# A change to a kernel

A Trainium2 kernel in raw Bass for eight cores. Each change is traced through the code before it is run; then its result is given, and at the end why.

## The inputs

From the reference program:

~~~python
D_MODEL = 1024
BATCH = 8
SEQ = 2048
DEPTH = 1
N_HEADS = 8
HEAD_DIM = 128
ATTN_WIDTH = N_HEADS * HEAD_DIM
CONV_WIDTH = D_MODEL
CONV_K = 3
MOBA_BLOCK = 256
MOBA_TOPK = 3
QUERY_CHUNK = 64
D_FF = 2816
LN_EPS = 1e-5
ALPHA = (2.0 * DEPTH) ** 0.25
BETA = (8.0 * DEPTH) ** -0.25
SPLITS = (ATTN_WIDTH, 2 * ATTN_WIDTH, 3 * ATTN_WIDTH,
          3 * ATTN_WIDTH + CONV_WIDTH, 3 * ATTN_WIDTH + 2 * CONV_WIDTH,
          3 * ATTN_WIDTH + 3 * CONV_WIDTH)
PROJ_COLS = 3 * ATTN_WIDTH + 3 * CONV_WIDTH + 2 * D_MODEL
def setup_inputs(seed: int = 0) -> dict:
    key = jax.random.key(seed)
    ks = jax.random.split(key, 20)
    nrm = jax.random.normal
    L = DEPTH
    x = nrm(ks[0], (BATCH, SEQ, D_MODEL), jnp.float32)
    ffn1_w_up = nrm(ks[1], (L, D_MODEL, 2 * D_FF), jnp.float32) * D_MODEL ** -0.5
    ffn1_w_down = nrm(ks[2], (L, D_FF, D_MODEL), jnp.float32) * (D_FF ** -0.5 * BETA)
    ln1_g = 1.0 + 0.02 * nrm(ks[3], (L, D_MODEL), jnp.float32)
    ln1_b = 0.02 * nrm(ks[4], (L, D_MODEL), jnp.float32)
    col_scale = jnp.ones((PROJ_COLS,), jnp.float32).at[2 * ATTN_WIDTH:3 * ATTN_WIDTH].set(BETA)
    w_in = nrm(ks[5], (L, D_MODEL, PROJ_COLS), jnp.float32) * D_MODEL ** -0.5 * col_scale
    b_gate = 0.1 * nrm(ks[6], (L, 2 * D_MODEL), jnp.float32)
    conv_w = nrm(ks[7], (L, CONV_K, CONV_WIDTH), jnp.float32) * CONV_K ** -0.5
    conv_b = 0.02 * nrm(ks[8], (L, CONV_WIDTH), jnp.float32)
    w_proj_attn = nrm(ks[9], (L, ATTN_WIDTH, D_MODEL), jnp.float32) * ATTN_WIDTH ** -0.5
    w_proj_conv = nrm(ks[10], (L, CONV_WIDTH, D_MODEL), jnp.float32) * CONV_WIDTH ** -0.5
    w_out = nrm(ks[11], (L, D_MODEL, D_MODEL), jnp.float32) * (D_MODEL ** -0.5 * BETA)
    ln2_g = 1.0 + 0.02 * nrm(ks[12], (L, D_MODEL), jnp.float32)
    ln2_b = 0.02 * nrm(ks[13], (L, D_MODEL), jnp.float32)
    ffn2_w_up = nrm(ks[14], (L, D_MODEL, 2 * D_FF), jnp.float32) * D_MODEL ** -0.5
    ffn2_w_down = nrm(ks[15], (L, D_FF, D_MODEL), jnp.float32) * (D_FF ** -0.5 * BETA)
    ln3_g = 1.0 + 0.02 * nrm(ks[16], (L, D_MODEL), jnp.float32)
    ln3_b = 0.02 * nrm(ks[17], (L, D_MODEL), jnp.float32)
    return {"x": x, "ffn1_w_up": ffn1_w_up, "ffn1_w_down": ffn1_w_down,
            "ln1_g": ln1_g, "ln1_b": ln1_b, "w_in": w_in, "b_gate": b_gate,
            "conv_w": conv_w, "conv_b": conv_b, "w_proj_attn": w_proj_attn,
            "w_proj_conv": w_proj_conv, "w_out": w_out, "ln2_g": ln2_g, "ln2_b": ln2_b,
            "ffn2_w_up": ffn2_w_up, "ffn2_w_down": ffn2_w_down,
            "ln3_g": ln3_g, "ln3_b": ln3_b}
~~~

## The kernel

This version passes the check below. Parts that the changes do not touch are left out, as marked.

~~~python
from contextlib import ExitStack
import numpy as np
import concourse.bass as bass
import concourse.mybir as mybir
from concourse.bass_utils import run_bass_kernel_spmd
F32 = mybir.dt.float32
BF16 = mybir.dt.bfloat16
ALU = mybir.AluOpType
AF = mybir.ActivationFunctionType
AX = mybir.AxisListType
D = 1024
S = 2048
T = 512
NT = S // T
DFF = 2816
NJ = DFF // 128
NH = 8
ALPHA = 2.0 ** 0.25
LN_EPS = 1e-5
EPS_S = LN_EPS / (ALPHA * ALPHA)
C_FFN = 0.5 / ALPHA
C_MIX = 1.0 / ALPHA
# ... lines 23 to 40 left out
    kind = unit[0]
    if kind == "U":
        _, t, w, j, u = unit
        b0 = (2 * j + u) * 8
        return "U%d" % w, range(b0, b0 + 8)
    if kind == "D":
        _, t, w, n = unit
        return "D%d" % w, range(n * 22, n * 22 + 22)
    if kind in ("K", "Q", "W"):
# ... lines 50 to 53 left out
        _, t, c, p = unit
        return "C", range((3 * c + p) * 8, (3 * c + p) * 8 + 8)
    if kind in ("GA", "PP"):
# ... lines 57 to 63 left out
def pack_weights(inp):
# ... lines 65 to 68 left out
    def group(stage, b0, W, col0, nk):
        for k in range(nk):
            put(stage, b0 + k, W[k * 128:(k + 1) * 128, col0:col0 + 128])
# ... lines 72 to 87 left out
    for c in range(8):
# ... lines 89 to 91 left out
        for u in range(2):
            group("GP", 8 * GP_POS["GA", c, u], w_in, 6144 + 1024 * u + c * 128, 8)
            W = inp["w_proj_attn" if u == 0 else "w_proj_conv"][0]
# ... lines 95 to 103 left out
    return np.ascontiguousarray(np.concatenate(parts, axis=1))
NV = 96
V_LN = [(0, 8), (16, 24), (32, 40)]
V_BG = 48
V_CW = (64, 72, 80)
V_CB = 88
NCST = 256 + 64
def pack_cst():
# ... lines 112 to 116 left out
    pb = np.zeros((2, 4, 8), np.float32)
    for ti in range(2):
        for sub in range(4):
            blk = 2 * (ti + 2) + sub // 2
            pb[ti, sub, blk] = -NEG
# ... lines 122 to 129 stand in the diff
    return 4 * t + s + 1
def row_pieces(t, s):
# ... lines 132 to 145 stand in the diff
def turns_of(t, s):
    n = row_chunks(t, s)
    return [range(c, min(c + 8, n)) for c in range(0, n, 8)]
# ... lines 149 to 158 stand in the diff
    for i in sorted(pieces):
        out += pieces[i]
    return out
HELD = 4
def mixed(convs, ups):
    out = []
    convs, ups = list(convs), list(ups)
    step = max(1, len(ups) // max(1, len(convs)))
# ... lines 167 to 182 left out
def stage_rows(t):
    rows = rows_of(t)
    fill = fill_of(t)
    weight = [22 if u[0] == "D" else 0 if u[0][0] == "L" else 8 for u in fill]
    total = sum(weight)
# ... lines 188 to 227 stand in the diff
        if t >= 2:
# ... lines 229 to 234 stand in the diff
        gp = [(k, t, c, u) for (k, c, u) in GP_ORDER]
        tail = []
        for x in last:
            tail += x + [gp.pop(0)]
        if t < 3:
            gp = with_norm(gp, t + 1, 0, 0, 2)
        out += tail + gp
# ... lines 242 to 248 stand in the diff
PANEL_NO = {}
PANEL_END = {}
# ... lines 251 to 258 left out
class Signals:
# ... lines 260 to 264 left out
    def sig(self, name, *key):
        self.count[name] += 1
        self.values[(name,) + key] = self.count[name]
        return self.handle[name], 1
# ... lines 269 to 272 left out
    def at(self, name, *key):
        if self.known is None:
# ... lines 275 to 281 stand in the diff
def build_program(table):
    nc = bass.Bass("TRN2", target_bir_lowering=False)
    xT = nc.dram_tensor("xT", [D, S], F32, kind="ExternalInput").ap()
    wpk = nc.dram_tensor("wpk", [PANELS * 128 * 2048], F32, kind="ExternalInput").ap()
    vecd = nc.dram_tensor("vec", [128, NV], F32, kind="ExternalInput").ap()
# ... lines 287 to 291 left out
    with ExitStack() as es:
        def sb(name, shape, dt):
            return es.enter_context(nc.sbuf_tensor(name, shape, dt))
# ... lines 295 to 301 stand in the diff
        qa = sb("qa", [128, NH, T], BF16)
# ... lines 303 to 309 stand in the diff
        ub = [sb("ub%d" % i, [128, T + 2], F32) for i in range(2)]
        sh = sb("sh", [128, T], F32)
        sa = sb("sa", [128, T], F32)
        uhalo = sb("uhalo", [128, 8, 2], F32)
        vec = sb("vecs", [128, NV], F32)
        hb = sb("hb", [128, 16], F32)
        past = sb("past", [128, 2, 4, 8], F32)
        identb = sb("identb", [128, 128], BF16)
# ... lines 318 to 323 left out
        ksum = sb("ksum", [128, NH, 8], F32)
        kmT = sb("kmT", [128, NH, 8], BF16)
        bm = [sb("bm%d" % i, [128, 8], F32) for i in range(2)]
# ... lines 327 to 339 stand in the diff
            base = xf3 if t == 3 and li > 0 else xf
            return base[:, c * T:(c + 1) * T]
        def back(t, c):
            return xf3[:, c * T:(c + 1) * T] if t == 3 else hF[:, 8 + 2 * c:10 + 2 * c, :].rearrange("p a s -> p (a s)").bitcast(F32)
# ... lines 344 to 347 left out
        def merged(t, c):
            return hF[:, c, :] if t < 3 else xb[0][:, c, :]
# ... lines 350 to 354 left out
        bank_of = {}
        freed_by = {}
        def take_bank(key, b, *freed):
            before = freed_by.get(b, ())
            freed_by[b] = freed
            bank_of[key] = b
            return b, before
# ... lines 362 to 368 stand in the diff
                return take_bank(key, b, *freed)
            def open_bank(before):
                for f in before:
                    e.wait_ge(*at(*f))
            here = {"panel": -1}
            def weight(unit, i):
                blk = blocks_of(unit)[1][i]
# ... lines 376 to 380 left out
            def group(unit, b, rhs, first=None):
                _, blocks = blocks_of(unit)
                last = len(blocks) - 1
                for i in range(len(blocks)):
                    gi, w, c0 = weight(unit, i)
                    if first:
                        first(i)
                    ins = e.matmul(pbk[b][:, :], lhsT=w[:, c0:c0 + 128], rhs=rhs(i), start=(i == 0), stop=(i == last))
                    if i == last:
                        ins.then_inc(*sig("mm", *unit))
                    if PANEL_END[gi] == (unit, i):
                        if i < last:
                            ins.then_inc(*sig("mm", "panel", gi))
                            panel_freed[gi] = ("mm", "panel", gi)
                        else:
                            panel_freed[gi] = ("mm",) + unit
            def up(t, w, j, u):
                unit = ("U", t, w, j, u)
# ... lines 399 to 405 stand in the diff
                if j == 0 and u == 0:
                    if w == 1 and t == 0:
                        def first(k):
                            if k % 2 == 0:
                                e.wait_ge(*at("xbq%d" % (k // 2)))
                    elif w == 1:
                        e.wait_ge(*at("xbl%d" % t))
                    else:
                        def first(k):
                            e.wait_ge(*at("xbn", t, 1, k))
                group(unit, b, lambda k: xb[t % 2][:, k, :], first)
            def down(t, w, n):
# ... lines 418 to 426 stand in the diff
                    b, before = any_bank(("LM", t, li, m), ("lnd", t, li, "mean" if m == 0 else "var"))
                    open_bank(before)
                    e.wait_ge(*at("acc", t, li, 7, m))
                    e.matmul(pbk[b][:, :], lhsT=onesf[:], rhs=a, start=True, stop=True).then_inc(*sig("mm", "LM", t, li, m))
            def keys(t, h):
                unit = ("K", t, h)
                b, before = any_bank(unit, ("kt", t, h), ("ks", t, h))
                open_bank(before)
                def first(k):
                    if h == 0:
                        e.wait_ge(*at("xbn", t, 0, k))
# ... lines 438 to 457 left out
            def gate_scores(t):
# ... lines 459 to 463 left out
                for sub in range(4):
                    for h in range(NH):
                        j = sub * 8 + h
                        ins = e.matmul(pbk[b][:, j * 8:(j + 1) * 8], lhsT=qa[:, h, sub * 128:(sub + 1) * 128],
                                       rhs=kmT[:, h, :], start=True, stop=True)
                ins.then_inc(*sig("mm", "GS", t))
            def scores(t, h, s, half):
                if (h, s, half) == (0, 0, 0):
                    e.wait_ge(*at("qv", t, NH - 1))
                    e.wait_ge(*at("kt", t, NH - 1))
                    if t == 0:
# ... lines 475 to 489 stand in the diff
                    else:
                        e.matmul(pbk[b][:, 0:n], lhsT=q, rhs=kt(h)[:, k0:k0 + n], start=True, stop=False, skip_group_check=True)
                        e.matmul(pbk[b][:, n - 128:n], lhsT=identb[:], rhs=trineg[:], start=False, stop=True,
                                 skip_group_check=True).then_inc(*sig("mm", *key))
            def turn(t, h, s, half):
                chunks = turns_of(t, s)[half]
# ... lines 496 to 525 stand in the diff
                open_bank(before)
                group(unit, b, lambda k: xb[t % 2][:, k, :])
            def gate(t, c, u):
                unit = ("GA", t, c, u)
                b, before = any_bank(unit, ("sga", t, c, u))
                open_bank(before)
                group(unit, b, lambda k: xb[t % 2][:, k, :])
            def project(t, c, u):
# ... lines 534 to 549 stand in the diff
                if kind == "U":
                    up(*x[1:])
                elif kind == "D":
# ... lines 553 to 559 left out
                elif kind == "V":
                    values(*x[1:])
# ... lines 562 to 581 stand in the diff
                    gate(*x[1:])
                elif kind == "PP":
# ... lines 584 to 587 left out
        def _(e):
# ... lines 589 to 592 left out
            def up_gate(t, w, j):
                i = j % 3
                e.wait_ge(*at("mm", "U", t, w, j, 0))
# ... lines 596 to 602 stand in the diff
            def square(kind, t, w, n):
                _, li = stat_after((kind, t, w))
# ... lines 605 to 609 left out
            def norm_scale(t, li):
                _, a2 = accs(t, li)
                e.wait_ge(*at("lnd", t, li, "var"))
                e.activation(out=a2, in_=a2, func=AF.Ln, bias=epst[:, 0:1], scale=1.0).then_inc(*sig("rstd", t, li, 0))
                e.wait_ge(*at("rstd", t, li, 0))
                e.activation(out=a2, in_=a2, func=AF.Exp, scale=-0.5).then_inc(*sig("rstd", t, li, 1))
            def norm_out(t, li, c):
# ... lines 617 to 625 stand in the diff
            def keys(t, h):
                e.wait_ge(*at("mm", "K", t, h))
# ... lines 628 to 635 stand in the diff
                e.wait_ge(*at("bias", t, h, s))
# ... lines 637 to 657 stand in the diff
                    e.wait_ge(*at("mm", "C", t, c, 0))
                    wait_free("sh")
                    free["sh"] = ("ub", t, c)
                    e.copy(out=sh[:], in_=pbk[bank_of["C", t, c, 0]][:, :]).then_inc(*sig("cvh", t, c))
                elif p == 1:
                    wait_free(("ub", c % 2))
# ... lines 664 to 686 left out
            for x in PLAN:
# ... lines 688 to 690 left out
                elif kind == "D":
                    square("D", x[1], x[2], x[3])
                elif kind == "W":
# ... lines 694 to 701 stand in the diff
                    values(*x[1:3])
                elif kind == "EX":
                    exps(*x[1:])
# ... lines 705 to 711 stand in the diff
                    gate(*x[1:])
        @block.vector
        def _(e):
# ... lines 715 to 729 stand in the diff
                    return
                e.wait_ge(*at("sq", t, li, n))
                if n == 1:
                    e.tensor_tensor(out=a2, in0=sq(0)[:], in1=sq(1)[:], op=ALU.add).then_inc(*sig("acc", t, li, 1, 1))
# ... lines 734 to 736 left out
            def resid(kind, t, w, n):
                _, li = stat_after((kind, t, w))
                a1, _ = accs(t, li)
                x = old = xfc(t, li, n)
                if kind == "W":
                    key, coef = ("W", t, n), 0.5 * C_MIX
                    old = back(t, n)
                    e.wait_ge(*at("mm", *key))
                    e.wait_ge(*at("rl%d" % n, t))
# ... lines 746 to 752 stand in the diff
                                       op1=ALU.add).then_inc(*sig("resid", kind, t, w, n))
                e.wait_ge(*at("resid", kind, t, w, n))
                if n == 1:
                    e.tensor_tensor(out=a1, in0=xfc(t, li, 0), in1=x, op=ALU.add).then_inc(*sig("acc", t, li, 1, 0))
# ... lines 757 to 767 left out
                e.tensor_scalar(out=a1, in0=pbk[bank_of["LM", t, li, 0]][:, :], scalar1=1.0 / D, scalar2=None,
                                op0=ALU.mult).then_inc(*sig("lnd", t, li, "mean"))
# ... lines 770 to 773 left out
                e.scalar_tensor_tensor(out=a2, in0=pbk[bank_of["LM", t, li, 1]][:, :], scalar=1.0 / D, in1=a2,
                                       op0=ALU.mult, op1=ALU.subtract).then_inc(*sig("lnd", t, li, "var"))
# ... lines 776 to 785 left out
                e.tensor_tensor(out=x, in0=x, in1=a2, op=ALU.mult).then_inc(*sig("xhat", t, li, c, 0))
                e.wait_ge(*at("xhat", t, li, c, 0))
                e.tensor_tensor(out=x, in0=x, in1=a1, op=ALU.add).then_inc(*sig("xhat", t, li, c, 1))
            def keys(t, h):
                e.wait_ge(*at("kt", t, h))
                e.tensor_reduce(out=ksum[:, h, 2 * t:2 * t + 2],
                                in_=pbk[bank_of["K", t, h]][:, :].rearrange("p (a b) -> p a b", a=2),
                                axis=AX.X, op=ALU.add).then_inc(*sig("ks", t, h))
            def key_means(t):
                e.wait_ge(*at("ks", t, NH - 1))
                if t == 0:
                    e.wait_ge(*at("setup", "km"))
                e.tensor_scalar(out=kmT[:, :, 2 * t:2 * t + 2], in0=ksum[:, :, 2 * t:2 * t + 2], scalar1=1.0 / 256.0,
                                scalar2=None, op0=ALU.mult).then_inc(*sig("km", t))
            def queries(t, h):
                e.wait_ge(*at("mm", "Q", t, h))
                e.tensor_scalar(out=qa[:, h, :], in0=pbk[bank_of["Q", t, h]][:, :], scalar1=SCALE, scalar2=None,
# ... lines 803 to 810 stand in the diff
                    e.wait_ge(*at("pastl"))
                e.tensor_tensor(out=Gm[:].rearrange("p (a h b) -> p a h b", h=8, b=8),
                                in0=pbk[bank_of["GS", t]][:, 0:256].rearrange("p (a h b) -> p a h b", h=8, b=8),
                                in1=past[:, t - 2, :, :].unsqueeze(2).to_broadcast([128, 4, 8, 8]),
                                op=ALU.add).then_inc(*sig("gsel", t, "Gm"))
                e.wait_ge(*at("gsel", t, "Gm"))
                for j in range(32):
                    e.max(out=top8[:, j, :], in_=Gm[:, j * 8:(j + 1) * 8]).then_inc(*sig("gsel", t, "top", j))
                e.wait_ge(*at("gsel", t, "top", 31))
                e.tensor_tensor(out=blkb[:], in0=Gm[:].rearrange("p (a b) -> p a b", b=8),
                                in1=top8[:, :, 3:4].to_broadcast([128, 32, 8]), op=ALU.is_ge).then_inc(*sig("gsel", t, "sel"))
                e.wait_ge(*at("gsel", t, "sel"))
# ... lines 823 to 866 stand in the diff
                                negate=True).then_inc(*sig("negm", t, h, s, 1))
# ... lines 868 to 892 stand in the diff
                    e.wait_ge(*at("mm", "C", t, c, 1))
                    e.wait_ge(*at("cvh", t, c))
# ... lines 895 to 918 left out
                    e.tensor_tensor(out=merged(t, c), in0=tb[(2 * c) % 4][:], in1=g[:], op=ALU.add).then_inc(*sig("mrg", t, c))
            e.wait_ge(*at("vecl"))
            e.tensor_scalar(out=hb[:], in0=vec[:, V_BG:V_BG + 16], scalar1=0.5, scalar2=None, op0=ALU.mult).then_inc(*sig("cons", "hb"))
            for x in PLAN:
# ... lines 923 to 942 left out
                    values(*x[1:3])
                elif kind == "GS":
# ... lines 945 to 952 stand in the diff
                    conv(*x[1:])
                elif kind == "PP":
                    project(*x[1:])
        @block.gpsimd
        def _(e):
# ... lines 958 to 965 left out
            def load_xb(t):
                if t >= 2:
                    e.wait_ge(*at("mm", "U", t - 2, 2, NJ - 1, 1))
                e.dma_start(out=xb[t % 2][:], in_=xTv[:, :, t * T:(t + 1) * T]).then_inc(*landed("xbl%d" % t))
            for q in range(4):
                if q == 0:
                    feed(0)
                e.dma_start(out=xb[0][:, 2 * q:2 * q + 2, :], in_=xTv[:, 2 * q:2 * q + 2, 0:T]).then_inc(*landed("xbq%d" % q))
            e.memset(onesf[:], 1.0).then_inc(*sig("setup", "ones"))
# ... lines 975 to 980 stand in the diff
            e.dma_start(out=trineg[:], in_=cstd[:, 128:256]).then_inc(*landed("tril"))
            for gi in range(NSLOT, len(PANEL_FEED)):
# ... lines 983 to 1033 left out
    _, table = build_program(None)
# ... lines 1035 to 1040 left out
    B = x.shape[0]
    wp = pack_weights(inputs)
    vec = pack_vec(inputs)
# ... lines 1044 to 1053 left out
~~~

## The check

Each version is built for the chip and then run in the instruction-level simulator with its race detector on. The run must end, and the outputs must be finite and agree with the reference within bounds. A version can fail by a data race, a semaphore race, a deadlock, NaN or inf, wrong values, a read of memory that it has not written, or a refusal by the build. The simulator fills memory that was never written with NaN and refuses most reads of bytes that still belong to an earlier tile.

## Change 1, to the kernel above

~~~diff
--- before.py
+++ after.py
@@ -122,8 +122,8 @@
             pb[ti, sub, blk + 1:] = NEG
     c[:, 256:320] = pb.reshape(1, 64)
     return c
-def tanh_form(t, w):
-    return (t, w) not in ((0, 1), (3, 2))
+def tanh_form(t, w, j):
+    return (t, w) not in ((0, 1), (3, 2)) and ((t, w) != (1, 1) or j >= 8)
 def rows_of(t):
     return [(h, s) for h in range(NH) for s in range(4)]
 def row_chunks(t, s):
@@ -132,14 +132,12 @@
     n = 128 * row_chunks(t, s)
     return [(k, min(512, n - k)) for k in range(0, n, 512)]
 def row_exps(t, s):
-    out = []
-    for p, (k0, n) in enumerate(row_pieces(t, s)):
-        if t < 2:
-            out.append((p, k0, n, 0))
-        else:
-            for k in range(k0, k0 + n, 256):
-                out.append((p, k, min(256, k0 + n - k), k // 256))
-    return out
+    n = 128 * row_chunks(t, s)
+    if t < 2:
+        return [(0, n, 0, 0)]
+    return [(k, min(256, n - k), k // 256, 0 if k < 1024 else 1) for k in range(0, n, 256)]
+def exp_of(t, s, p):
+    return max(i for i, (k, n, _, _) in enumerate(row_exps(t, s)) if k < 512 * p + 512)
 def score_halves(t, s):
     n = len(row_pieces(t, s))
     return range(0, min(2, n)), range(2, n)
@@ -149,10 +147,12 @@
 def stage_ffn(t, w):
     out = [("U", t, w, j, u) for j in range(NJ) for u in range(2)]
     return out + [("D", t, w, n) for n in range(8)]
-def with_norm(units, t, li, at, step):
+def with_norm(units, t, li, at, step, rows=True):
     pieces = {at: [("LM", t, li)], at + 1: [("LR", t, li)]}
     for c in range(8):
         pieces.setdefault(at + 2 + c * step, []).append(("LX", t, li, c))
+        if rows:
+            pieces[at + 2 + c * step].append(("LF", t, li, c))
     out = []
     for i, x in enumerate(units):
         out += pieces.pop(i, []) + [x]
@@ -188,40 +188,34 @@
     done = 0
     out = []
     def turned(p, half):
+        if half and len(turns_of(t, p[2])) == 1:
+            return []
         return [("T",) + p + (half,), (("TD",) if half == 0 else ("TA",)) + p]
     def product(p):
-        return [("PV", t, p[1], p[2] // 2), ("AO", t, p[1], p[2] // 2)] if p[2] % 2 == 1 else []
-    p = None
-    pending = []
+        return [("PV",) + p, ("DV",) + p]
+    def back(p):
+        return [("OT",) + p] + ([("AO", t, p[1], p[2] // 2)] if p[2] % 2 == 1 else [])
+    p = pp = None
     for r, (h, s) in enumerate(rows):
         mine = []
         while fill and (done < total * (r + 1) / len(rows) or fill[0][0][0] == "L"):
             done += weight.pop(0)
             mine.append(fill.pop(0))
         row = (t, h, s)
-        two = len(row_pieces(t, s)) > 2
         k = max(1, (len(mine) + 1) // 3)
         A, B, C = mine[:k], mine[k:2 * k], mine[2 * k:]
-        out += [("S",) + row + (0,), ("S",) + row + (1,), ("RM",) + row + (0,)]
-        if p:
-            out += [("SC",) + p]
-        out += [("RM",) + row + (1,)]
-        out += A + pending + [("EX",) + row + (0,)]
-        pending = []
-        if p:
-            out += turned(p, 0)
-        out += B + [("EX",) + row + (1,)]
-        if p and len(turns_of(t, p[2])) > 1:
-            out += turned(p, 1)
+        out += [("S",) + row + (0,), ("S",) + row + (1,), ("RM",) + row + (0,), ("RM",) + row + (1,)]
+        out += A + (product(pp) if pp else []) + [("EX",) + row + (0,)]
+        out += turned(p, 0) if p else []
+        out += B + (back(pp) if pp else []) + [("EX",) + row + (1,)]
+        out += turned(p, 1) if p else []
         out += C
-        if p:
-            pending = product(p)
-        p = row
-    last = [[("SC",) + p] + pending, turned(p, 0), turned(p, 1) if len(turns_of(t, p[2])) > 1 else [], product(p)]
+        pp, p = p, row
+    last = [product(pp) + turned(p, 0), back(pp) + turned(p, 1), product(p), back(p)]
     return out + fill, last
 def plan():
     out = stage_ffn(0, 1)
-    out += with_norm([("U", 1, 1, j, u) for j in range(8) for u in range(2)], 0, 0, 3, 1)
+    out += with_norm([("U", 1, 1, j, u) for j in range(8) for u in range(2)], 0, 0, 3, 1, False)
     for t in range(NT):
         kqv = [("K", t, h) for h in range(NH)] + [("Q", t, h) for h in range(NH)]
         kqv += [("V", t, i, sp) for i in range(4) for sp in range(2)]
@@ -229,6 +223,9 @@
             kqv.append(("GS", t))
         if t > 0:
             kqv = with_norm(kqv, t - 1, 1, 3, 2)
+        else:
+            for c in range(8):
+                kqv.insert(9 + 2 * c, ("LF", 0, 0, c))
         out += kqv
         rows, last = stage_rows(t)
         out += [("X", t)] + rows + [("X", None)]
@@ -242,7 +239,7 @@
         out += [("W", t, n) for n in range(8)]
     out += with_norm([("D", 2, 2, n) for n in range(8 - HELD, 8)], 3, 1, 1, 0)
     out += with_norm([x for x in stage_ffn(3, 2)], 2, 2, 4, 2)
-    out += [("LM", 3, 2), ("LR", 3, 2)] + [("LX", 3, 2, c) for c in range(8)]
+    out += [("LM", 3, 2), ("LR", 3, 2)] + [(k, 3, 2, c) for c in range(8) for k in ("LX", "LF")]
     return out
 PLAN = plan()
 PANEL_FEED = []
@@ -275,7 +272,7 @@
             return self.handle[name], 1
         return self.handle[name], self.known[(name,) + key]
 SIGNALS = ["mm", "silu", "gh", "hid", "resid", "sq", "acc", "lnd", "rstd", "xhat", "xbn", "xfn", "kt", "ks", "km", "qv",
-           "vva", "vvd", "gsel", "bmax", "negm", "bias", "expp", "psc", "ta", "td", "ao", "cvh", "halo_in", "ub",
+           "vva", "vvd", "gsel", "bmax", "negm", "bias", "expp", "ta", "td", "rec", "dv", "ao", "cvh", "halo_in", "ub",
            "halo_out", "tapa", "tap", "co", "sga", "gy", "mrg", "setup", "cons", "xfl", "vecl", "identl", "tril", "pastl"] + \
           ["xbl%d" % t for t in range(1, NT)] + ["xbq%d" % q for q in range(4)] + ["slot%d" % i for i in range(NSLOT)] + \
           ["spw%d" % c for c in range(8)] + ["rl%d" % c for c in range(8)] + ["st%d" % c for c in range(8)]
@@ -295,7 +292,7 @@
         G = Signals(nc, es, SIGNALS, table)
         sig, at, landed = G.sig, G.at, G.landed
         KT = sb("KT", [128, NH * S], BF16)
-        VV = sb("VV", [128, S // 128, D], BF16)
+        VV = sb("VV", [128, S // 128, NH, 130], BF16)
         xf = sb("xf", [128, 8 * T], F32)
         xb = [sb("xb%d" % i, [128, 8, T], BF16) for i in range(2)]
         hF = sb("hF", [128, 24, T], BF16)
@@ -303,7 +300,8 @@
         co = sb("co", [128, 8, T], BF16)
         ring = [sb("ring%d" % i, [128, 2048], BF16) for i in range(NSLOT)]
         P = [sb("P%d" % i, [128, S], BF16) for i in range(2)]
-        PT = sb("PT", [128, 16, 256], BF16)
+        PT = [sb("PT%d" % i, [128, 16, 128], BF16) for i in range(2)]
+        ob = [sb("ob%d" % i, [128, 128], BF16) for i in range(2)]
         acc1 = sb("acc1", [128, T], F32)
         acc2 = sb("acc2", [128, T], F32)
         tb = [sb("tb%d" % i, [128, T], F32) for i in range(4)]
@@ -327,13 +325,20 @@
         bmk = [sb("bmk%d" % i, [128, 8], F32) for i in range(2)]
         negm = [sb("negm%d" % i, [128, 1], F32) for i in range(2)]
         bias = [sb("bias%d" % i, [128, 8], F32) for i in range(2)]
-        den = [sb("den%d" % i, [128, 8], F32) for i in range(2)]
-        dsum = [sb("dsum%d" % i, [128, 2], F32) for i in range(2)]
-        pbk = [es.enter_context(nc.psum_tensor("pb%d" % i, [128, T], F32)) for i in range(8)]
+        rden = [sb("rden%d" % i, [128, 1], F32) for i in range(2)]
+        scr = es.enter_context(nc.psum_tensor("scr", [128, 4 * T], F32))
+        pbk = [scr[:, i * T:(i + 1) * T] for i in range(4)] + [es.enter_context(nc.psum_tensor("pb%d" % i, [128, T], F32)) for i in range(4, 8)]
         block = es.enter_context(nc.Block())
         xf3 = KT[:, 0:8 * T * 2].bitcast(F32)
         late = KT[:, 8 * T * 2:8 * T * 4].bitcast(F32)
         pturn = pbk[4][:, :].bitcast(BF16)
+        pback = pbk[5][:, 384:512].bitcast(BF16)
+        def prod(h, s):
+            o = 130 * ((4 * h + s) % 2)
+            return pbk[5][:, o:o + 129]
+        def scores_at(t, h, s, k0, n):
+            o = T * ((4 * h + s) % 2) if t == 0 else 0
+            return scr[:, o + k0:o + k0 + n]
         def kt(h):
             return KT[:, h * S:(h + 1) * S]
         def xfc(t, li, c):
@@ -362,7 +367,7 @@
         panel_freed = {}
         @block.tensor
         def _(e):
-            banks = {"n": 0, "all": list(range(8)), "scores": 0, "of_scores": [0, 1, 2, 3]}
+            banks = {"n": 0, "all": [0, 1, 2, 3, 6, 7]}
             def any_bank(key, *freed):
                 b = banks["all"][banks["n"] % len(banks["all"])]
                 banks["n"] += 1
@@ -399,7 +404,7 @@
                 if u == 1:
                     freed = ("hid", t, w, j)
                 else:
-                    freed = ("gh", t, w, j) if tanh_form(t, w) else ("silu", t, w, j)
+                    freed = ("gh", t, w, j) if tanh_form(t, w, j) else ("silu", t, w, j)
                 b, before = any_bank(unit, freed)
                 open_bank(before)
                 first = None
@@ -418,9 +423,12 @@
                 unit = ("D", t, w, n)
                 b, before = any_bank(unit, ("resid", "D", t, w, n))
                 open_bank(before)
+                def first(k):
+                    if n == 0 and k >= NJ - 3:
+                        e.wait_ge(*at("hid", t, w, k))
                 if n == 0:
-                    e.wait_ge(*at("hid", t, w, NJ - 1))
-                group(unit, b, lambda k: hF[:, k, :])
+                    e.wait_ge(*at("hid", t, w, NJ - 4))
+                group(unit, b, lambda k: hF[:, k, :], first)
             def norm_sums(t, li):
                 a1, a2 = accs(t, li)
                 for m, a in enumerate((a1, a2)):
@@ -475,15 +483,11 @@
                         e.wait_ge(*at("identl"))
                         e.wait_ge(*at("tril"))
                 pieces = row_pieces(t, s)
-                exps = row_exps(t, s)
                 q = qa[:, h, s * 128:(s + 1) * 128]
                 for p in score_halves(t, s)[half]:
                     k0, n = pieces[p]
-                    done_with = max(x for x, (o, _, _, _) in enumerate(exps) if o == p)
                     key = ("S", t, h, s, p)
-                    ring_of = banks["of_scores"]
-                    b, before = take_bank(key, ring_of[banks["scores"] % len(ring_of)], ("expp", t, h, s, done_with))
-                    banks["scores"] += 1
+                    b, before = take_bank(key, (4 * h + s) % 2 if t == 0 else p, ("expp", t, h, s, exp_of(t, s, p)))
                     open_bank(before)
                     if p < len(pieces) - 1:
                         e.matmul(pbk[b][:, 0:n], lhsT=q, rhs=kt(h)[:, k0:k0 + n], start=True, stop=True).then_inc(*sig("mm", *key))
@@ -496,30 +500,35 @@
                 key = ("T", t, h, s, half)
                 b, before = take_bank(key, 4, ("td", t, h, s) if half == 0 else ("ta", t, h, s))
                 open_bank(before)
-                if half == 0:
-                    e.wait_ge(*at("psc", t, h, s))
+                e.wait_ge(*at("expp", t, h, s, max(i for i, x in enumerate(row_exps(t, s)) if x[3] == half or t < 2)))
                 p = P[(4 * h + s) % 2]
                 ins = None
                 for i, c in enumerate(chunks):
                     ins = e.transpose(pturn[:, i * 128:(i + 1) * 128], p[:, c * 128:(c + 1) * 128], identb[:])
                 ins.then_inc(*sig("mm", *key))
-            def weighted(t, h, j):
-                key = ("PV", t, h, j)
-                b, before = take_bank(key, 5, ("ao", t, h, j))
-                open_bank(before)
-                if h == 0 and j == 0:
+            def weighted(t, h, s):
+                r = 4 * h + s
+                if (t, r) == (0, 0):
+                    e.wait_ge(*at("setup", "vones"))
+                if r == 0:
                     e.wait_ge(*at("vva", t, 3))
                     e.wait_ge(*at("vvd", t, 3))
-                for s in (2 * j, 2 * j + 1):
-                    e.wait_ge(*at("td", t, h, s))
-                    if len(turns_of(t, s)) > 1:
-                        e.wait_ge(*at("ta", t, h, s))
-                n = row_chunks(t, 2 * j + 1)
+                if r >= 2:
+                    e.wait_ge(*at("dv", t, *rows_of(t)[r - 2]))
+                e.wait_ge(*at("td", t, h, s))
+                if len(turns_of(t, s)) > 1:
+                    e.wait_ge(*at("ta", t, h, s))
+                n = row_chunks(t, s)
                 for c in range(n):
-                    q0 = 128 if c == n - 1 else 0
-                    ins = e.matmul(pbk[b][:, q0:256], lhsT=VV[:, c, h * 128:(h + 1) * 128], rhs=PT[:, c, q0:256],
-                                   start=(c == 0), stop=(c == n - 1), skip_group_check=True)
-                ins.then_inc(*sig("mm", *key))
+                    ins = e.matmul(prod(h, s), lhsT=PT[r % 2][:, c, :], rhs=VV[:, c, h, 0:129], start=(c == 0), stop=(c == n - 1),
+                                   skip_group_check=True)
+                ins.then_inc(*sig("mm", "PV", t, h, s))
+            def turn_back(t, h, s):
+                e.wait_ge(*at("dv", t, h, s))
+                if s % 2 == 0 and (h, s) != (0, 0):
+                    ph, ps = rows_of(t)[4 * h + s - 1]
+                    e.wait_ge(*at("ao", t, ph, ps // 2))
+                e.transpose(pback[:, (s % 2) * 128:(s % 2) * 128 + 128], ob[s % 2][:], identb[:]).then_inc(*sig("mm", "OT", t, h, s))
             def conv(t, c, p):
                 unit = ("C", t, c, p)
                 b, before = any_bank(unit, (("cvh", t, c), ("ub", t, c), ("co", t, c))[p])
@@ -534,16 +543,18 @@
                 unit = ("PP", t, c, u)
                 b, before = any_bank(unit, ("gy", t, c, u))
                 open_bank(before)
-                if c == 0:
-                    e.wait_ge(*(at("ao", t, NH - 1, 1) if u == 0 else at("co", t, 7)))
-                group(unit, b, lambda k: (qa if u == 0 else co)[:, k, :])
+                def first(k):
+                    if c == 0:
+                        e.wait_ge(*(at("ao", t, k, 1) if u == 0 else at("co", t, k)))
+                group(unit, b, lambda k: (qa if u == 0 else co)[:, k, :], first)
             def out_proj(t, n):
                 unit = ("W", t, n)
                 b, before = any_bank(unit, ("resid", "W", t, 0, n))
                 open_bank(before)
-                if n == 0:
-                    e.wait_ge(*at("mrg", t, 7))
-                group(unit, b, lambda k: merged(t, k))
+                def first(k):
+                    if n == 0:
+                        e.wait_ge(*at("mrg", t, k))
+                group(unit, b, lambda k: merged(t, k), first)
             e.wait_ge(*at("setup", "ones"))
             for x in PLAN:
                 kind = x[0]
@@ -562,20 +573,15 @@
                 elif kind == "GS":
                     gate_scores(*x[1:])
                 elif kind == "X":
-                    if x[1] is None:
-                        banks["all"] = [0, 1, 2, 3, 6, 7]
-                    elif x[1] < 2:
-                        banks["all"], banks["of_scores"] = [2, 3, 6, 7], [0, 1]
-                    elif x[1] == 2:
-                        banks["all"], banks["of_scores"] = [3, 6, 7], [0, 1, 2]
-                    else:
-                        banks["all"], banks["of_scores"] = [6, 7], [0, 1, 2, 3]
+                    banks["all"] = {None: [0, 1, 2, 3, 6, 7], 0: [2, 3, 6, 7], 1: [2, 3, 6, 7], 2: [3, 6, 7], 3: [6, 7]}[x[1]]
                 elif kind == "S":
                     scores(*x[1:])
                 elif kind == "T":
                     turn(*x[1:])
                 elif kind == "PV":
                     weighted(*x[1:])
+                elif kind == "OT":
+                    turn_back(*x[1:])
                 elif kind == "C":
                     conv(*x[1:])
                 elif kind == "GA":
@@ -596,7 +602,7 @@
                 wait_free(("tb", i))
                 free["tb", i] = ("hid", t, w, j)
                 pb = pbk[bank_of["U", t, w, j, 0]]
-                if tanh_form(t, w):
+                if tanh_form(t, w, j):
                     e.activation(out=tb[i][:], in_=pb[:, :], func=AF.Tanh, scale=0.5).then_inc(*sig("silu", t, w, j))
                 else:
                     e.activation(out=tb[i][:], in_=pb[:, :], func=AF.Silu).then_inc(*sig("silu", t, w, j))
@@ -617,9 +623,13 @@
                 g0, b0 = V_LN[li]
                 x = xfc(t, li, c)
                 e.wait_ge(*at("xhat", t, li, c, 1))
+                e.activation(out=xb[t % 2][:, c, :], in_=x, func=AF.Identity, bias=vec[:, b0 + c:b0 + c + 1],
+                             scale=vec[:, g0 + c:g0 + c + 1]).then_inc(*sig("xbn", t, li, c))
+            def norm_rows(t, li, c):
+                g0, b0 = V_LN[li]
+                x = xfc(t, li, c)
+                e.wait_ge(*at("xhat", t, li, c, 1))
                 if li < 2:
-                    e.activation(out=xb[t % 2][:, c, :], in_=x, func=AF.Identity, bias=vec[:, b0 + c:b0 + c + 1],
-                                 scale=vec[:, g0 + c:g0 + c + 1]).then_inc(*sig("xbn", t, li, c))
                     e.wait_ge(*at("xbn", t, li, c))
                 e.activation(out=x, in_=x, func=AF.Identity, bias=vec[:, b0 + c:b0 + c + 1],
                              scale=vec[:, g0 + c:g0 + c + 1]).then_inc(*sig("xfn", t, li, c))
@@ -628,8 +638,8 @@
                 e.copy(out=kt(h)[:, t * T:(t + 1) * T], in_=pbk[bank_of["K", t, h]][:, :]).then_inc(*sig("kt", t, h))
             def values(t, i):
                 e.wait_ge(*at("mm", "V", t, i, 0))
-                e.copy(out=VV[:, 4 * t:4 * t + 2, i * 256:(i + 1) * 256],
-                       in_=pbk[bank_of["V", t, i, 0]][:, :].rearrange("p (a b) -> p a b", a=2)).then_inc(*sig("vva", t, i))
+                e.copy(out=VV[:, 4 * t:4 * t + 2, 2 * i:2 * i + 2, 0:128],
+                       in_=pbk[bank_of["V", t, i, 0]][:, :].rearrange("p (a h b) -> p a h b", a=2, h=2)).then_inc(*sig("vva", t, i))
             def exps(t, h, s, half):
                 r = 4 * h + s
                 rows = rows_of(t)
@@ -637,21 +647,18 @@
                 if r >= 2 and half == 0:
                     ph, ps = rows[r - 2]
                     e.wait_ge(*at("mm", "T", t, ph, ps, len(turns_of(t, ps)) - 1))
-                for i, (p, k0, n, blk) in enumerate(row_exps(t, s)):
-                    if p not in score_halves(t, s)[half]:
-                        continue
-                    c0 = k0 % 512
-                    b = negm[r % 2][:, 0:1] if t < 2 else bias[r % 2][:, blk:blk + 1]
-                    e.activation(out=P[r % 2][:, k0:k0 + n], in_=pbk[bank_of["S", t, h, s, p]][:, c0:c0 + n], func=AF.Exp,
-                                 bias=b, scale=1.0, accum_out=den[r % 2][:, i:i + 1]).then_inc(*sig("expp", t, h, s, i))
+                for i, (k0, n, blk, part) in enumerate(row_exps(t, s)):
+                    if part == half:
+                        b = negm[r % 2][:, 0:1] if t < 2 else bias[r % 2][:, blk:blk + 1]
+                        e.activation(out=P[r % 2][:, k0:k0 + n], in_=scores_at(t, h, s, k0, n), func=AF.Exp, bias=b,
+                                     scale=1.0).then_inc(*sig("expp", t, h, s, i))
             def turn(t, h, s):
                 n = len(turns_of(t, s)[1])
                 e.wait_ge(*at("mm", "T", t, h, s, 1))
-                e.copy(out=PT[:, 8:8 + n, (s % 2) * 128:(s % 2) * 128 + 128],
-                       in_=pturn[:, 0:n * 128].rearrange("p (c q) -> p c q", q=128)).then_inc(*sig("ta", t, h, s))
-            def weighted(t, h, j):
-                e.wait_ge(*at("mm", "PV", t, h, j))
-                e.copy(out=qa[:, h, j * 256:(j + 1) * 256], in_=pbk[5][:, 0:256]).then_inc(*sig("ao", t, h, j))
+                e.copy(out=PT[s % 2][:, 8:8 + n, :], in_=pturn[:, 0:n * 128].rearrange("p (c q) -> p c q", q=128)).then_inc(*sig("ta", t, h, s))
+            def back(t, h, j):
+                e.wait_ge(*at("mm", "OT", t, h, 2 * j + 1))
+                e.copy(out=qa[:, h, j * 256:(j + 1) * 256], in_=pback[:, :]).then_inc(*sig("ao", t, h, j))
             def conv(t, c, p):
                 u = ub[c % 2]
                 if p == 0:
@@ -694,8 +701,10 @@
                     square("W", x[1], 0, x[2])
                 elif kind == "LM":
                     norm_scale(*x[1:])
-                elif kind == "LX":
+                elif kind == "LX" and x[2] < 2:
                     norm_out(*x[1:])
+                elif kind == "LF":
+                    norm_rows(*x[1:])
                 elif kind == "K":
                     keys(*x[1:])
                 elif kind == "V" and x[3] == 0:
@@ -705,7 +714,7 @@
                 elif kind == "TA":
                     turn(*x[1:])
                 elif kind == "AO":
-                    weighted(*x[1:])
+                    back(*x[1:])
                 elif kind == "C":
                     conv(*x[1:])
                 elif kind == "GA":
@@ -715,15 +724,19 @@
             def up(t, w, j, u):
                 i = j % 3
                 if u == 0:
-                    if tanh_form(t, w):
+                    if tanh_form(t, w, j):
                         e.wait_ge(*at("silu", t, w, j))
                         e.scalar_tensor_tensor(out=tb[i][:], in0=tb[i][:], scalar=1.0, in1=pbk[bank_of["U", t, w, j, 0]][:, :],
                                                op0=ALU.add, op1=ALU.mult).then_inc(*sig("gh", t, w, j))
                 else:
                     e.wait_ge(*at("mm", "U", t, w, j, 1))
-                    e.wait_ge(*(at("gh", t, w, j) if tanh_form(t, w) else at("silu", t, w, j)))
-                    e.tensor_tensor(out=hF[:, j, :], in0=tb[i][:], in1=pbk[bank_of["U", t, w, j, 1]][:, :],
-                                    op=ALU.mult).then_inc(*sig("hid", t, w, j))
+                    e.wait_ge(*(at("gh", t, w, j) if tanh_form(t, w, j) else at("silu", t, w, j)))
+                    if tanh_form(t, w, NJ - 1) and not tanh_form(t, w, j):
+                        e.scalar_tensor_tensor(out=hF[:, j, :], in0=tb[i][:], scalar=2.0, in1=pbk[bank_of["U", t, w, j, 1]][:, :],
+                                               op0=ALU.mult, op1=ALU.mult).then_inc(*sig("hid", t, w, j))
+                    else:
+                        e.tensor_tensor(out=hF[:, j, :], in0=tb[i][:], in1=pbk[bank_of["U", t, w, j, 1]][:, :],
+                                        op=ALU.mult).then_inc(*sig("hid", t, w, j))
             def add_square(t, li, n):
                 _, a2 = accs(t, li)
                 if n == 0:
@@ -746,7 +759,7 @@
                     if t < 3:
                         e.wait_ge(*at("spw%d" % n, t + 1))
                 else:
-                    key, coef = ("D", t, w, n), (0.5 * C_FFN if tanh_form(t, w) else C_FFN)
+                    key, coef = ("D", t, w, n), (0.5 * C_FFN if tanh_form(t, w, NJ - 1) else C_FFN)
                     e.wait_ge(*at("mm", *key))
                     e.wait_ge(*(at("xfl", t) if w == 1 else at("xfn", t, 1, n)))
                 e.scalar_tensor_tensor(out=x, in0=pbk[bank_of[key]][:, :], scalar=coef, in1=old, op0=ALU.mult,
@@ -803,8 +816,8 @@
                                 op0=ALU.mult).then_inc(*sig("qv", t, h))
             def values(t, i):
                 e.wait_ge(*at("mm", "V", t, i, 1))
-                e.tensor_copy(out=VV[:, 4 * t + 2:4 * t + 4, i * 256:(i + 1) * 256],
-                              in_=pbk[bank_of["V", t, i, 1]][:, :].rearrange("p (a b) -> p a b", a=2)).then_inc(*sig("vvd", t, i))
+                e.tensor_copy(out=VV[:, 4 * t + 2:4 * t + 4, 2 * i:2 * i + 2, 0:128],
+                              in_=pbk[bank_of["V", t, i, 1]][:, :].rearrange("p (a h b) -> p a h b", a=2, h=2)).then_inc(*sig("vvd", t, i))
             def select(t):
                 e.wait_ge(*at("mm", "GS", t))
                 if t == 2:
@@ -823,44 +836,33 @@
                 e.tensor_scalar(out=blkb[:], in0=blkb[:], scalar1=-1.0, scalar2=-NEG, op0=ALU.add,
                                 op1=ALU.mult).then_inc(*sig("gsel", t, "bias"))
             def row_max(t, h, s, half):
-                i = (4 * h + s) % 2
-                pieces = row_pieces(t, s)
-                todo = score_halves(t, s)[half]
+                i = s % 2
+                last = len(row_pieces(t, s)) - 1
+                keys = 128 * row_chunks(t, s)
                 if t < 2:
-                    n = len(pieces)
-                    for p in todo:
-                        k0, w = pieces[p]
-                        e.wait_ge(*at("mm", "S", t, h, s, p))
-                        pb = pbk[bank_of["S", t, h, s, p]]
-                        if n == 1:
-                            e.tensor_reduce(out=negm[i][:, 0:1], in_=pb[:, 0:w], axis=AX.X, op=ALU.max,
-                                            negate=True).then_inc(*sig("bias", t, h, s))
-                        else:
-                            e.tensor_reduce(out=bm[i][:, p:p + 1], in_=pb[:, 0:w], axis=AX.X,
-                                            op=ALU.max).then_inc(*sig("bmax", t, h, s, p))
-                    if n > 1 and half == 0:
-                        e.wait_ge(*at("bmax", t, h, s, n - 1))
-                        e.tensor_reduce(out=negm[i][:, 0:1], in_=bm[i][:, 0:n], axis=AX.X, op=ALU.max,
+                    if half == 0:
+                        e.wait_ge(*at("mm", "S", t, h, s, last))
+                        e.tensor_reduce(out=negm[i][:, 0:1], in_=scores_at(t, h, s, 0, keys), axis=AX.X, op=ALU.max,
                                         negate=True).then_inc(*sig("bias", t, h, s))
                     return
                 nb = len(row_exps(t, s))
-                for p in todo:
-                    k0, w = pieces[p]
-                    e.wait_ge(*at("mm", "S", t, h, s, p))
-                    pb = pbk[bank_of["S", t, h, s, p]]
-                    b0, full = k0 // 256, w // 256
-                    if full:
-                        e.tensor_reduce(out=bm[i][:, b0:b0 + full], in_=pb[:, 0:full * 256].rearrange("p (a b) -> p a b", b=256),
-                                        axis=AX.X, op=ALU.max).then_inc(*sig("bmax", t, h, s, b0 + full - 1))
-                    if w % 256:
-                        e.tensor_reduce(out=bm[i][:, b0 + full:b0 + full + 1], in_=pb[:, full * 256:w],
-                                        axis=AX.X, op=ALU.max).then_inc(*sig("bmax", t, h, s, b0 + full))
                 if half == 0:
+                    e.wait_ge(*at("mm", "S", t, h, s, 1))
+                    e.tensor_reduce(out=bm[i][:, 0:4], in_=scores_at(t, h, s, 0, 1024).rearrange("p (a b) -> p a b", b=256),
+                                    axis=AX.X, op=ALU.max).then_inc(*sig("bmax", t, h, s, 0))
                     return
+                e.wait_ge(*at("mm", "S", t, h, s, last))
+                full = (keys - 1024) // 256
+                if full:
+                    e.tensor_reduce(out=bm[i][:, 4:4 + full], in_=scores_at(t, h, s, 1024, 256 * full).rearrange("p (a b) -> p a b", b=256),
+                                    axis=AX.X, op=ALU.max).then_inc(*sig("bmax", t, h, s, 1))
+                if keys % 256:
+                    e.tensor_reduce(out=bm[i][:, nb - 1:nb], in_=scores_at(t, h, s, keys - 128, 128),
+                                    axis=AX.X, op=ALU.max).then_inc(*sig("bmax", t, h, s, 2))
                 if (h, s) == (0, 0):
                     e.wait_ge(*at("gsel", t, "bias"))
                 sel = blkb[:, s * 8 + h, 0:nb]
-                e.wait_ge(*at("bmax", t, h, s, nb - 1))
+                e.wait_ge(*at("bmax", t, h, s, 2 if keys % 256 else 1))
                 e.tensor_tensor(out=bmk[i][:, 0:nb], in0=bm[i][:, 0:nb], in1=sel, op=ALU.add).then_inc(*sig("negm", t, h, s, 0))
                 e.wait_ge(*at("negm", t, h, s, 0))
                 e.tensor_reduce(out=negm[i][:, 0:1], in_=bmk[i][:, 0:nb], axis=AX.X, op=ALU.max,
@@ -868,25 +870,17 @@
                 e.wait_ge(*at("negm", t, h, s, 1))
                 e.tensor_scalar(out=bias[i][:, 0:nb], in0=sel, scalar1=negm[i][:, 0:1], scalar2=None,
                                 op0=ALU.add).then_inc(*sig("bias", t, h, s))
-            def row_scale(t, h, s):
-                i = (4 * h + s) % 2
-                n = len(row_exps(t, s))
-                e.wait_ge(*at("expp", t, h, s, n - 1))
-                total = den[i][:, 0:1]
-                if n > 1:
-                    e.tensor_reduce(out=dsum[i][:, 0:1], in_=den[i][:, 0:n], axis=AX.X, op=ALU.add).then_inc(*sig("psc", t, h, s, "sum"))
-                    e.wait_ge(*at("psc", t, h, s, "sum"))
-                    total = dsum[i][:, 0:1]
-                e.reciprocal(out=dsum[i][:, 1:2], in_=total).then_inc(*sig("psc", t, h, s, "rec"))
-                e.wait_ge(*at("psc", t, h, s, "rec"))
-                w = 128 * row_chunks(t, s)
-                e.tensor_scalar(out=P[i][:, 0:w], in0=P[i][:, 0:w], scalar1=dsum[i][:, 1:2], scalar2=None,
-                                op0=ALU.mult).then_inc(*sig("psc", t, h, s))
             def turn(t, h, s):
                 n = len(turns_of(t, s)[0])
                 e.wait_ge(*at("mm", "T", t, h, s, 0))
-                e.tensor_copy(out=PT[:, 0:n, (s % 2) * 128:(s % 2) * 128 + 128],
-                              in_=pturn[:, 0:n * 128].rearrange("p (c q) -> p c q", q=128)).then_inc(*sig("td", t, h, s))
+                e.tensor_copy(out=PT[s % 2][:, 0:n, :], in_=pturn[:, 0:n * 128].rearrange("p (c q) -> p c q", q=128)).then_inc(*sig("td", t, h, s))
+            def divide(t, h, s):
+                pv = prod(h, s)
+                e.wait_ge(*at("mm", "PV", t, h, s))
+                e.reciprocal(out=rden[s % 2][:], in_=pv[:, 128:129]).then_inc(*sig("rec", t, h, s))
+                e.wait_ge(*at("rec", t, h, s))
+                e.tensor_scalar(out=ob[s % 2][:], in0=pv[:, 0:128], scalar1=rden[s % 2][:, 0:1], scalar2=None,
+                                op0=ALU.mult).then_inc(*sig("dv", t, h, s))
             def conv(t, c, p):
                 u = ub[c % 2]
                 if p == 1:
@@ -945,8 +939,8 @@
                     select(*x[1:])
                 elif kind == "RM":
                     row_max(*x[1:])
-                elif kind == "SC":
-                    row_scale(*x[1:])
+                elif kind == "DV":
+                    divide(*x[1:])
                 elif kind == "TD":
                     turn(*x[1:])
                 elif kind == "C":
@@ -975,6 +969,7 @@
             e.memset(epst[:], EPS_S).then_inc(*sig("setup", "eps"))
             e.memset(uhalo[:], 0.0).then_inc(*sig("setup", "halo"))
             e.memset(kmT[:], 0.0).then_inc(*sig("setup", "km"))
+            e.memset(VV[:, :, :, 128:130], 1.0).then_inc(*sig("setup", "vones"))
             for gi in range(1, NSLOT):
                 feed(gi)
             e.dma_start(out=identb[:], in_=cstd[:, 0:128]).then_inc(*landed("identl"))
~~~

### Trace

1. The diff, hunk by hunk.
 - `tanh_form` takes j: (1,1) with j<8 uses Silu.
 - `row_exps` drops the piece index; `exp_of` is new.
 - `with_norm` emits LF.
 - `stage_rows` delays PV/DV/OT/AO by one row; SC is gone.
 - `plan` places LF for (0,0) inside `kqv`.
 - Signals: `psc` out; `rec` and `dv` in.
 - `VV` is [128,16,8,130], `PT` is two tiles, `ob` is two tiles; `den` and `dsum` become `rden`.
 - PSUM: `scr` spans banks 0-3. Bank 5 holds two products and `pback`.
 - PE: new scores banks, turn waits, `weighted`, `turn_back`, and per-block waits in down, project and out_proj.
 - ACT: `norm_rows`, `values`, `exps`, `turn`, `back`.
 - DVE: the 2.0 factor, `values`, `row_max`, `divide`.
 - Pool: memset of ones in `VV`.

2. Does mixing Silu and Tanh break (1,1)? Tanh gives (tanh(x/2)+1)·x = 2·silu(x). For j<8, `scalar=2.0` multiplies silu by two before `in1`. The residual uses `tanh_form(t, w, NJ - 1)`, true for (1,1), so 0.5·C_FFN suits all 22 blocks. For (0,1) the second test is false and C_FFN stays. The bank is freed by `silu` for j=7 and by `gh` for j=8, matching the signals emitted.

3. Layout. `VV` grows from 32768 to 16·8·130·2 = 33280 bytes; `PT` stays 8192; `ob` adds 512. Growth is about 1 KiB; NSLOT is not printed, so no total. In bank 5, prod slots take fp32 columns 0-128 and 130-258, and `pback` takes 384-511, which is 256 bf16 columns. The bytes are disjoint. The ones column: `e.memset(VV[:, :, :, 128:130], 1.0)`; the first PV waits on `("setup", "vones")`, and V copies write 0:128 only, so column 128 is written before any read.

4. Row exps. t=0,s=0: [(0,128,0,0)]. t=2,s=0, 1152 keys: five pieces, the last (1024,128,4,1). `exp_of(2,0,0)`=1, piece 1 gives 3, piece 2 gives 4. t=3,s=3: eight pieces, four per half. `turn` half 0 reads chunks 0-7, keys below 1024, and waits for the last exp with part 0; half 1 waits for the last one. The `psc` wait is replaced by the correct `expp`.

5. Row maxima. t=2,s=0: keys-1024 = 128, full=0, so `bm[:,4:5]` is written and `bmax` key 2 awaited. s=1: full=1, key 1. t=3,s=3: `bm[:,4:8]`. All nb columns are written. A read over two banks is allowed: the Trainium skill says trn2 can read multiple PSUM banks in one instruction.

6. SC carried the `expp` wait that protected `negm` and `bias`. Can DVE overwrite `negm[s % 2]` while EX two rows back reads it? At t=0, S(r) waits for expp(r-2) through bank r%2; at t=1, S(r) waits for expp(r-1). At t≥2 the last piece waits for the last expp of row r-1. DVE waits on that S before writing, so the order is transitive through PE.

7. Order for row r on PE: S(r), A, PV(r-2), T(r-1,0), B, OT(r-2), T(r-1,1), C. DVE: RM(r), DV(r-2), TD(r-1). ACT: EX(r,0), AO(r-2), EX(r,1), TA(r-1). PV(r-2) needs td(r-2), from the previous trip; OT needs dv(r-2), placed earlier; AO needs OT. No cycle shows. The final rows run `product(pp) + turned(p, 0)`, `back(pp) + turned(p, 1)`, `product(p)`, `back(p)`, in the same direction. Line groups that dispatch unknown kinds are partly left out.

8. Reuse of `PT` and `ob`. TD(r) writes `PT[s % 2]`; DV(r-2) already waited on PV(r-2) on DVE. TA(r) waits on T(r,1), after PV(r-2) on PE, and matmuls complete in program order. DV(r) writes `ob` after PV(r), which follows OT(r-2). These bytes are ordered.

9. Does bank 5 stay with one engine at a time? Against DVE: PV(r) follows OT(r-1), whose `e.wait_ge(*at("dv", t, h, s))` means DV(r-1) has finished. That pair is closed.

10. Against ACT: `back` reads `pback` in bank 5 after the odd OT. The next PE write there is PV of the following even row. Take t=1, h=0: AO of row 1 after OT(1) in trip 3; PV(2) comes in trip 4. PV(2) waits for `dv` row 0 and `td` row 2. `ta` does not exist, since chunks are at most 8 and `turned(p, 1)` is empty. S(4) in trip 4 waits for expp(3); ACT issues EX(3,0) before AO(1), so that wait says nothing about AO(1).

11. Could a fill group close it? `any_bank` cycles four banks [2,3,6,7] and waits for the group four uses back; with the fill spread over 32 rows such a wait need not reach past AO. The fill list is not printed, so no closure can be claimed from it. The explicit line, `e.wait_ge(*at("ao", t, ph, ps // 2))`, stands in `turn_back` and comes after PV. The old `take_bank(key, 5, ("ao", t, h, j))`, which put this wait before PV, was removed.

12. Extent: for t≥2 the `ta` of row 2 lies after AO(1) on ACT, so PV is ordered. For t=0 and 1 PE writes and ACT reads bank 5, all quadrants, unordered. DV(4) reading beside AO(3) at t=0 has the same gap. The Trainium skill's PSUM page says a collision depends on bank and quadrant, even at disjoint columns, and guards should be per bank.

13. Remaining places. At a new t, PP with c=0 waits for `ao` of all eight heads, so the first OT is safe. `down` waits for hid 18, then 19, 20, 21. `project` waits for ao(k) before block k. `norm_rows` waits for xbn before overwriting x in place. No second fault appears.

14. Weighing: values, reuse by bytes and queue order hold. The one gap is PV against AO in bank 5 at t=0 and 1, disjoint in bytes but a conflict of banks that no wait orders. A detector that works by bank would report it; one that works by bytes alone would let the version pass. The forecast is a race, with real doubt.

Verdict before the run: it fails with a data race (chance of passing: 46 in 100).

### Result

The version failed with a data race.

~~~text
PsumBankConflict: PSUM bank conflict (core 0): Activation READ(pb5) and the earlier PE WRITE(pb5) both use PSUM bank 5, partitions 0-31, and nothing orders them: the earlier instruction is PE instruction #1026 and engine Activation is only synchronized with PE instructions through #1005.
Prior Instruction I-1285 :  PE Matmult out=[dt.float32@pb5_set:[[512, 128], [1, 129]]] in=[dt.bfloat16@VV_set+2080:[[16640, 128], [1, 129]], dt.bfloat16@PT0_set+256:[[2048, 128], [1, 128]]] start_tensor_calc=False stop_tensor_calc=True tile_size=(128, 128) tile_position=(0, 0)  update:S[mm]++1
Current Instruction I-13211 : ACT TensorCopy out=[dt.bfloat16@qa_set:[[4096, 128], [1, 256]]] in=[dt.bfloat16@pb5_set+768:[[1024, 128], [1, 256]]]  update:S[ao]++1
~~~

## Trying a fix

Step 10 found it. PE #1026 is the last block (chunk 2, head 0) of PV(0,0,2), writing `pb5`; ACT's `pb5_set+768` read is AO(0,0,0). Moving the `ao` wait from `turn_back` into `weighted`, before each even row's product, orders them at every t.

~~~diff
--- before.py
+++ after.py
@@ -516,4 +516,7 @@
                 if r >= 2:
                     e.wait_ge(*at("dv", t, *rows_of(t)[r - 2]))
+                if s % 2 == 0 and r > 0:
+                    ph, ps = rows_of(t)[r - 1]
+                    e.wait_ge(*at("ao", t, ph, ps // 2))
                 e.wait_ge(*at("td", t, h, s))
                 if len(turns_of(t, s)) > 1:
@@ -526,7 +529,4 @@
             def turn_back(t, h, s):
                 e.wait_ge(*at("dv", t, h, s))
-                if s % 2 == 0 and (h, s) != (0, 0):
-                    ph, ps = rows_of(t)[4 * h + s - 1]
-                    e.wait_ge(*at("ao", t, ph, ps // 2))
                 e.transpose(pback[:, (s % 2) * 128:(s % 2) * 128 + 128], ob[s % 2][:], identb[:]).then_inc(*sig("mm", "OT", t, h, s))
             def conv(t, c, p):
~~~

AO of the preceding pair now finishes before PE writes bank 5 again, and DV of the even row follows through its own PV wait. AO stands one trip earlier in the plan, so the wait should add no cycle. No buffer or increment is added. The doubt is a fault hidden behind the first report, above all in the moved LF steps beside left-out code. Chance of passing: 85 in 100.

The patched version passed the check.

The run confirms that the moved wait closes the reported race and brings no deadlock; the patched version was not run on a chip. It cures the fault. At t=0 and 1 it gives up the overlap of the preceding AO with an even row's PV and with what PE issues after that PV up to the row's OT; at t≥2 the `ta` wait already put that AO before the PV. "before each even row's product" is too wide: `r > 0` leaves out row 0 of each t, where at a later t PP's `ao` waits of the previous t already hold.

## Why change 1 failed

Two engines that use one PSUM bank and quadrant must be ordered, even where their bytes are disjoint. The message applies this rule, and the Trainium skill's PSUM page states it. Before the change `take_bank(key, 5, ("ao", t, h, j))` with `open_bank` put the wait ahead of PV. By that page an overlap on a chip raises an error and can give wrong data; not run.

The trace in hindsight. The forecast was right. Steps 10 to 12 decided it; the message shows the pair at t=0, and t=1 was not reached. Step 1 is false: "delays PV/DV/OT/AO by one row". Before the change an odd row's PV already came two trips after its S, through `pending`; DV and OT are new. Step 11 rested on the left-out fill list; the message settles that nothing ordered this pair. Step 14's doubt about a detector that goes by bytes is settled too: it reports by bank. Step 12's second gap, DV of row 4 beside the AO of row 3 at t=0, is closed in the patched version, since DV follows a PV that waited for `ao`. Step 14 is false where it says "The one gap is PV against AO": it leaves out this second gap, which step 12 had found.

To carry over. When several results are packed into one PSUM bank, check that any two accesses to that bank by different engines that share a quadrant are ordered, directly or through other waits. Disjoint columns and two reads count too. Check also that a wait moved to a later instruction leaves no access to that bank ahead of it unordered.
